# A change to a kernel

A Trainium2 kernel in Tile. Each change is traced through the code before it is run; then its result is given, and at the end why.

## The inputs

From the reference program:

~~~python
D_MODEL = 1024
BATCH = 1
SEQ = 256
DEPTH = 2
GRID_W = 64
CTX_LEN = 256
RET_HEADS = 4
RET_DK = 128
RET_DV = 128
RET_CHUNK = 128
NA_HEADS = 8
NA_DH = 64
NA_WIN_R = 8
NA_WIN_C = 16
NA_QB = NA_WIN_C
NA_KBW = 2 * NA_WIN_C
POOL_SIZES = (2, 4, 8, 16)
POOL_GROUP = D_MODEL // len(POOL_SIZES)
MOE_GROUPS = 4
MOE_PER_GROUP = 8
MOE_EXPERTS = MOE_GROUPS * MOE_PER_GROUP
MOE_HIDDEN = D_MODEL // 2
MOE_TOPK = 2
ROPE_BASE = 10000.0
LN_EPS = 1e-5
N_MOD = 6
DEEPNORM_ALPHA = (2 * DEPTH) ** 0.25
DEEPNORM_BETA = (8 * DEPTH) ** -0.25
RET_QKW = RET_HEADS * RET_DK
RET_VW = RET_HEADS * RET_DV
NA_W = NA_HEADS * NA_DH
MIX_W = RET_VW + NA_W
OFF_RK = 0
OFF_RV = OFF_RK + RET_QKW
OFF_NK = OFF_RV + RET_VW
OFF_NV = OFF_NK + NA_W
KV_COLS = OFF_NV + NA_W
OFF_RQ = KV_COLS
OFF_RG = OFF_RQ + RET_QKW
OFF_NQ = OFF_RG + RET_VW
IN_COLS = OFF_NQ + NA_W
kernel_name = 'hybrid_retention_natten_pool_hmoe_dit'
_drawn_inputs = setup_inputs
def setup_inputs(seed: int = 0) -> dict:
    key = jax.random.key(seed)
    ks = jax.random.split(key, 21)
    f32 = jnp.float32
    def nrm(k, shape, scale):
        return jax.random.normal(k, shape, f32) * scale
    n_ab = (DEPTH + 1) // 2
    n_pool = DEPTH // 2
    base_log_decay = -(5.0 + jnp.arange(RET_HEADS, dtype=f32)) * jnp.log(2.0)
    return {
        'x': nrm(ks[0], (BATCH, SEQ, D_MODEL), 1.0),
        'c': nrm(ks[1], (BATCH, D_MODEL), 1.0),
        'ctx': nrm(ks[2], (BATCH, CTX_LEN, D_MODEL), 1.0),
        'c_ctx': nrm(ks[3], (D_MODEL,), 1.0),
        'w_mod': nrm(ks[4], (DEPTH, D_MODEL, N_MOD * D_MODEL), 0.5 * D_MODEL ** -0.5),
        'b_mod': nrm(ks[5], (DEPTH, N_MOD * D_MODEL), 0.02),
        'ln_g': 1.0 + nrm(ks[6], (DEPTH, 2, D_MODEL), 0.02),
        'ln_b': nrm(ks[7], (DEPTH, 2, D_MODEL), 0.02),
        'ab_w_in': nrm(ks[8], (n_ab, D_MODEL, IN_COLS), D_MODEL ** -0.5),
        'ab_w_out': nrm(ks[9], (n_ab, MIX_W, D_MODEL), DEEPNORM_BETA * MIX_W ** -0.5),
        'ab_log_decay': base_log_decay + nrm(ks[10], (n_ab, 2, RET_HEADS), 0.05),
        'ab_rpb': nrm(ks[11], (n_ab, NA_HEADS, 2 * NA_WIN_R - 1, 2 * NA_WIN_C - 1), 0.1),
        'pool_w': nrm(ks[12], (n_pool, len(POOL_SIZES), POOL_GROUP, POOL_GROUP), DEEPNORM_BETA * POOL_GROUP ** -0.5),
        'pool_scale': 1.0 + nrm(ks[13], (n_pool, D_MODEL), 0.1),
        'moe_w_r1': nrm(ks[14], (DEPTH, D_MODEL, MOE_GROUPS), D_MODEL ** -0.5),
        'moe_b_r1': nrm(ks[15], (DEPTH, MOE_GROUPS), 0.01),
        'moe_w_r2': nrm(ks[16], (DEPTH, MOE_GROUPS, D_MODEL, MOE_PER_GROUP), D_MODEL ** -0.5),
        'moe_b_r2': nrm(ks[17], (DEPTH, MOE_GROUPS, MOE_PER_GROUP), 0.01),
        'moe_w_gate': nrm(ks[18], (DEPTH, MOE_EXPERTS, D_MODEL, MOE_HIDDEN), D_MODEL ** -0.5),
        'moe_w_up': nrm(ks[19], (DEPTH, MOE_EXPERTS, D_MODEL, MOE_HIDDEN), D_MODEL ** -0.5),
        'moe_w_down': nrm(ks[20], (DEPTH, MOE_EXPERTS, MOE_HIDDEN, D_MODEL), DEEPNORM_BETA * MOE_HIDDEN ** -0.5),
    }
def setup_inputs(seed=0):
    import zlib
    import numpy as np
    out = dict(_drawn_inputs(seed))
    spreads = {}
    factors = {'ctx': 2.889,
     'b_mod': 4.933,
     'ab_log_decay': 24.008,
     'ab_rpb': 64.0,
     'pool_scale': 5.708,
     'moe_b_r1': 200.0,
     'moe_b_r2': 47.877}
    for name, (base, spread) in spreads.items():
        noise = np.random.default_rng([zlib.crc32(name.encode()), seed]).standard_normal(out[name].shape)
        drawn = base * np.exp(spread * noise) if base else spread * noise
        out[name] = jnp.asarray(drawn.astype(out[name].dtype))
    for name, factor in factors.items():
        out[name] = (out[name] * factor).astype(out[name].dtype)
    return out
~~~

## The kernel

This version passes the check below. Parts that the changes do not touch are left out, as marked.

~~~python
import math
from contextlib import ExitStack
import numpy as np
import concourse.bass as bass
import concourse.tile as tile
from concourse import mybir
from concourse._compat import with_exitstack
F32 = mybir.dt.float32
I32 = mybir.dt.int32
F32R = mybir.dt.float32r
AF = mybir.ActivationFunctionType
ALU = mybir.AluOpType
AX = mybir.AxisListType
PSUM = bass.MemoryType.PSUM
P = 128
SEQ = 256
D = 1024
NJ = 8
GRID_W = 64
HR = 4
# ... lines 21 to 27 left out
NB = 136
# ... lines 29 to 42 left out
    for tt in range(2):
# ... lines 44 to 80 left out
def kern(ctx: ExitStack, tc: tile.TileContext, x, c, cx, c_ctx, w_mod, b_mod, ln, w_in, w_out,
         log_decay, bias, pool_w, pool_scale, wr, br, w_gate, w_up, w_down, consts, band, out):
    nc = tc.nc
    V, S, G, T = nc.vector, nc.scalar, nc.gpsimd, nc.tensor
    keep = ctx.enter_context(tc.tile_pool(name="keep", bufs=1))
# ... lines 86 to 89 left out
    kc = keep.tile([P, C_END], F32, name="kc")
    h = keep.tile([P, 2, D], F32, name="h")
    tp = keep.tile([P, 2, NJ, P], F32, name="tp")
    one1 = keep.tile([P, 1], F32, name="one1")
    ones = one1.to_broadcast([P, P])
    scc = keep.tile([P, 2, NJ], F32, name="scc")
    rows = keep.tile([P, D], F32, name="rows")
    zb = keep.tile([P, 2], mybir.dt.bfloat16, name="zb")
    bm = keep.tile([96, P], F32, name="bm")
    mods = dpool.tile([2, 6 * D], F32, name="mods")
    fus = dpool.tile([4, 2, D], F32, name="fus")
    ident = kc[:, C_ID:C_ID + P]
# ... lines 102 to 105 left out
    def bc():
        return ring.tile([P, D], F32, tag="bc", name="bc")
    nrow = [0]
    def row_load(src):
        n = src.shape[0]
        r = -(-nrow[0] // n) * n % 4
        nrow[0] = r + n
        G.dma_start(out=rows.rearrange("(g r) n -> g r n", r=32)[r:r + n, 0, :], in_=src)
        return range(r, r + n)
    def row_cast(rs):
        ts = []
        for r in rs:
            t = bc()
            G.partition_broadcast(t, rows[32 * r:32 * r + 1, :], channels=P)
            ts.append(t)
        return ts
    def bvec(src):
        return row_cast(row_load(src))
# ... lines 124 to 133 stand in the diff
            nc.sync.dma_start(out=w[0].rearrange("p (j n) -> p j n", j=NJ), in_=src)
        else:
            for k in range(2):
                nc.sync.dma_start(out=w[k].rearrange("p (j n) -> p j n", j=4), in_=src[:, 4 * k:4 * k + 4])
    def mod_piece(pp, w, L, m, half, col=None, cs=None, summed=False):
        lo = m * D + half * 512
        wj = w if summed else [v[:, 512 * j:512 * j + 512] for v in w for j in range(NJ // len(w))]
        r = 4 * (12 * L + 2 * m + half)
        pm = pp.tile([P, 512], F32, tag="ps", name="pm")
        for g in range(4):
            T.matmul(pm[32 * g:32 * g + 32, 0:P], ident[0:96, r + g:r + g + 1].to_broadcast([96, 32]), bm, start=True, stop=False)
        for j in range(len(wj)):
            cj = ones[:, 0:32] if summed else scc[:, 0, j:j + 1].to_broadcast([P, 32]) if col is None else cs[:, j, :]
            for g in range(4):
                T.matmul(pm[32 * g:32 * g + 32, 0:P], cj, wj[j][:, g * P:g * P + P], start=False, stop=j == len(wj) - 1)
# ... lines 149 to 153 left out
        if col is not None:
            pt = pp.tile([P, 512], F32, tag="ps", name="pt")
            T.transpose(pt[:, 0:P], mr, ident)
            V.tensor_copy(col[:, :, 4 * half:4 * half + 4], pt[:, 0:P].rearrange("p (g s r) -> p s g r", g=4, s=2)[:, :, :, 0])
        else:
            G.dma_start(out=mods[L, lo:lo + 512].rearrange("(g n) -> g n", g=4), in_=mr.rearrange("(g r) n -> g r n", r=32)[:, 0, :])
    def fuse(f, i, L, which, m):
        f = f[0:8, 0:512].rearrange("p (k n) -> p k n", k=4)
        G.dma_start(out=f[:, 0:2, :], in_=ln[L, which].rearrange("k (a b) -> a k b", a=8))
        G.dma_start(out=f[:, 2:4, :], in_=mods[L if which == 0 else L + 1, m * D:(m + 2) * D].rearrange("(k a b) -> a k b", k=2, a=8))
        G.tensor_mul(f[:, 0, :], f[:, 0, :], f[:, 3, :])
        G.tensor_mul(f[:, 1, :], f[:, 1, :], f[:, 3, :])
        G.tensor_add(f[:, 1, :], f[:, 1, :], f[:, 2, :])
        G.dma_start(out=fus[i].rearrange("k (a b) -> a k b", a=8), in_=f[:, 0:2, :])
    def layer_norm(z, g, b, dst, xn=True, done=None, rest=None):
        def as_z(ap, z):
            return ap.rearrange("p (a n) -> p a n", a=2) if len(z.shape) == 3 else ap
# ... lines 171 to 180 stand in the diff
            V.reciprocal(r0, r0)
            S.activation(r0, r0, AF.Sqrt)
            for hf in range(2):
                sl = slice(hf * 512, hf * 512 + 512)
                o, cut = dst(tt, hf)
                z_ = zs[hf]
                if len(z_.shape) == 3:
                    V.scalar_tensor_tensor(out=as_z(o, z_), in0=z_, scalar=mv[:, tt, 0:1], in1=as_z(g[:, sl], z_), op0=ALU.subtract, op1=ALU.mult)
                else:
                    V.scalar_tensor_tensor(out=o, in0=cut(z_), scalar=mv[:, tt, 0:1], in1=cut(g[:, sl]), op0=ALU.subtract, op1=ALU.mult)
            if rest:
                rest(tt, r0)
            for hf in range(0 if rest else 2):
                sl = slice(hf * 512, hf * 512 + 512)
# ... lines 195 to 205 stand in the diff
            zh, yv = h[:, tt, sl], y[tt, hf]
            if gate is not None:
                V.tensor_mul(yv, yv, gate[:, sl])
            if len(yv.shape) == 3:
                z3 = zh.rearrange("p (a n) -> p a n", a=2)
                V.scalar_tensor_tensor(out=z3, in0=z3, scalar=ALPHA, in1=yv, op0=ALU.mult, op1=ALU.add)
            else:
# ... lines 213 to 224 stand in the diff
        return tp[:, tt, 4 * hf:4 * hf + 4, :].rearrange("p j a -> p (j a)"), lambda v: v
    def flat_h(tt, hf):
        return h[:, tt, hf * 512:hf * 512 + 512], lambda v: v
    wgf = w_gate.rearrange("l e d h -> (l e) d h")
    wuf = w_up.rearrange("l e d h -> (l e) d h")
    wdf = w_down.rearrange("l e d h -> (l e) d h")
    slots = {}
    nslot = [0]
    def slot_at(k):
        if k not in slots:
            slots[k] = big_tile("slot")
        return slots[k]
    def slot():
        nslot[0] += 1
        return slot_at((nslot[0] - 1) % NSLOT)
    def expert_parts(eid, cond=None):
        kw = {} if cond is None else {"cond": cond}
        views = []
        def gu(hf):
            wv = slot().rearrange("p (m j n) -> p m j n", m=2, j=4)
            for m, src in ((0, wgf), (1, wuf)):
                s = src[bass.ds(eid, 1)].rearrange("o (p j) n -> p (o j) n", j=NJ)[:, 4 * hf:4 * hf + 4, :]
# ... lines 247 to 258 left out
    with ExitStack() as ax:
        at = ax.enter_context(tc.tile_pool(name="att", bufs=1))
        wk = ax.enter_context(tc.tile_pool(name="attw", bufs=2))
        pp = ax.enter_context(tc.tile_pool(name="attps", bufs=8, space=PSUM))
        def ps():
            return pp.tile([P, 512], F32, tag="ps", name="ps")
        hhi, hlo = [big_tile(f"h{i}", F32R).rearrange("p (j n) -> p j n", j=NJ) for i in range(2)]
# ... lines 266 to 277 left out
        cs = bq[:, 2048:2304].rearrange("p (j r) -> p j r", j=NJ)
        hraw = [t.rearrange("p (j n) -> p j n", j=NJ) for t in (bv_[:, 0:2048], bk[:, 2048:4096])]
        yT = tp.rearrange("p t j a -> p (t j a)").rearrange("p (j n) -> p j n", j=NJ)
        dd = tp.rearrange("p t j a -> p (t j a)").rearrange("p (k t n) -> p k t n", k=4, t=2)
        cc = at.tile([P, 2, NJ], F32, name="cc")
        nc.sync.dma_start(out=cc[:, 0, :], in_=c[0].rearrange("(p j) -> p j", j=NJ))
        nc.sync.dma_start(out=cc[:, 1, :], in_=c_ctx.rearrange("(p j) -> p j", j=NJ))
        ld = at.tile([P, 8], F32, name="ld")
        S.dma_start(out=ld, in_=log_decay[0].rearrange("a b -> (a b)").unsqueeze(0).partition_broadcast(P))
        S.dma_start(out=bm, in_=b_mod.rearrange("l (a b) -> (l a) b", b=P))
        V.memset(one1, 1.0)
        V.memset(zb, 0.0)
        side = []
        def pump(n):
            for _ in range(n):
                if side:
                    side.pop(0)()
        def split(raw, k):
            for i in range(2):
                sl = slice(1024 * i, 1024 * i + 1024)
                S.copy(whi[:, k, sl], raw[:, sl])
                V.tensor_sub(wlo[:, k, sl], raw[:, sl], whi[:, k, sl].bitcast(F32))
# ... lines 300 to 315 left out
        def turn(src, dst, lo, scale):
            def fin():
                pt = ps()
                for hh in range(HR):
                    T.transpose(pt[:, hh * P:hh * P + P], src[:, hh, :], ident)
                S.mul(dst[:, :, lo:lo + P], pt.rearrange("p (h n) -> p h n", h=HR), scale)
            side.append(fin)
        def rope(p, tt, dst, scale):
            p = p.rearrange("p (h d) -> p h d", h=HR)
            co = kc[:, C_COS + 64 * tt:C_COS + 64 * tt + 64].unsqueeze(1).to_broadcast([P, HR, 64])
            si = kc[:, C_SIN + 64 * tt:C_SIN + 64 * tt + 64].unsqueeze(1).to_broadcast([P, HR, 64])
# ... lines 327 to 334 left out
            G.tensor_sub(o[:, :, 0:64], o[:, :, 0:64], a)
            G.tensor_add(o[:, :, 64:128], o[:, :, 64:128], b)
            turn(o, dst, tt * P, scale)
        def rk_out(i, p):
            if i < 2:
                rope(p, i, rkT, 1.0)
            else:
                rt = bc()[:, 0:512]
                S.copy(rt, p)
                turn(rt.rearrange("p (h d) -> p h d", h=HR), rkT, i * P, 1.0)
        rg = tp[:, 0].rearrange("p j a -> p (j a)").rearrange("p (t n) -> p t n", t=2)
        blocks = [
            (0, [tok(t) for t in range(4)], rk_out, (0, 0, 0, 0), (0, 0, 1, 1)),
            (4, [tok(t) for t in range(2)], lambda i, p: rope(p, i, rqT, RET_SCALE), (0, 0), (1, 1)),
            (2, [feat(f, 512) for f in range(4)], lambda i, p: S.copy(nkT[:, i, :], p), (1, 1, 0, 0), (0, 0, 0, 0)),
            (6, [feat(f, 256) for f in range(4)], lambda i, p: S.mul(nqT[:, i, :], p[:, 0:256], 0.125), (0, 0, 0, 0), (0, 0, 0, 0)),
            (3, [tok(t) for t in range(4)], lambda i, p: S.copy(nv[:, i, :], p), (1, 1, 1, 1), (0, 1, 0, 1)),
            (1, [tok(t) for t in range(4)], lambda i, p: S.copy(rv[:, i, :], p), (1, 1, 1, 1), (1, 1, 1, 1)),
            (5, [tok(t) for t in range(2)], lambda i, p: S.activation(rg[:, i, :], p, AF.Silu), (1, 1), (1, 1)),
        ]
        soft, bxs = {}, {}
        def na_scores(f, qt):
            if qt == 0:
                bxs[f] = wk.tile([P, 16, GRID_W], F32, tag="bx", name="bx")
                G.dma_start(out=bxs[f], in_=bias[:, f])
            pr = [ps(), ps()]
            for e in range(2):
                T.matmul(pr[e], nqT[64 * e:64 * e + 64, f, qt * P:qt * P + P], nkT[64 * e:64 * e + 64, f, :], start=True, stop=True)
            for e in range(2):
                s = wk.tile([P, 512], F32, tag="nas", name="nas", bufs=4)
                mx = wk.tile([P, 4], F32, tag="namx", name="namx", bufs=4)
                bf = bxs[f].rearrange("p a b -> p (a b)")
                o = (6 * e + 2 - 2 * qt) * GRID_W
                step = 12 * GRID_W - o
                bv = bf[:, o:o + 256].unsqueeze(1).to_broadcast([P, 2, 256])
                ap_ = [list(a_) for a_ in bv.ap]
                ap_[1][0] = step
# ... lines 372 to 374 left out
                S.activation(s, s, AF.Exp, scale=-1.0, bias=mx[:, 0:1], accum_out=mx[:, 1:2])
                V.reciprocal(mx[:, 2:3], mx[:, 1:2])
                S.mul(s, s, mx[:, 2:3])
                soft[f, qt, e] = s
        def na_trans(f, qt):
            for e in range(2):
                s = soft.pop((f, qt, e))
                pt = ps()
                for k in range(4):
                    T.transpose(pt[:, k * P:k * P + P], s[:, k * P:k * P + P], ident)
                S.copy(pTt[e][:, :, qt * P:qt * P + P], pt.rearrange("p (k n) -> p k n", k=4))
        def na_out(f):
            po = ps()
# ... lines 388 to 406 left out
        def ret_scores(hh):
            for a in range(2):
                p = ps()
# ... lines 410 to 413 left out
        def ret_out(hh):
            if not rpo:
                rpo.extend([ps(), ps()])
# ... lines 417 to 420 left out
        st = at.tile([P, 2, HR, 6], F32, name="st")
        mv = at.tile([P, 2, HR, 2], F32, name="mv")
        rs = at.tile([P, 2, HR], F32, name="rs")
        def ret_norm(tt):
            for hh in range(HR):
                V.bn_stats(out=st[:, tt, hh, :], in_=rpo[tt][:, hh * P:hh * P + P])
                V.bn_aggr(out=mv[:, tt, hh, :], in_=st[:, tt, hh, :])
            V.tensor_scalar(out=rs[:, tt, :], in0=mv[:, tt, :, 1], scalar1=EPS, scalar2=None, op0=ALU.add)
            V.reciprocal(rs[:, tt, :], rs[:, tt, :])
            S.activation(rs[:, tt, :], rs[:, tt, :], AF.Sqrt)
            for hh in range(HR):
                sl = slice(hh * P, hh * P + P)
                V.scalar_tensor_tensor(out=rg[:, tt, sl], in0=rpo[tt][:, sl], scalar=mv[:, tt, hh, 0:1], in1=rg[:, tt, sl],
                                       op0=ALU.subtract, op1=ALU.mult)
                V.tensor_scalar(out=rg[:, tt, sl], in0=rg[:, tt, sl], scalar1=rs[:, tt, hh:hh + 1], scalar2=None, op0=ALU.mult)
        def ret_trans():
            pts = []
            for tt in range(2):
                pts.append(ps())
                for hh in range(HR):
                    T.transpose(pts[tt][:, hh * P:hh * P + P], rg[:, tt, hh * P:hh * P + P], ident)
            for tt in range(2):
                pt = pts[tt].rearrange("p (h n) -> p h n", h=HR)
                S.copy(yy[0][:, 0, 0:4, tt * P:tt * P + P], pt)
                V.tensor_sub(yy[0][:, 1, 0:4, tt * P:tt * P + P], pt, yy[0][:, 0, 0:4, tt * P:tt * P + P].bitcast(F32))
        shs = at.tile([P, 2, 2, NJ], F32, name="shs")
        WO = (2, 3, 0, 1)
        steps = [(0, 0), (1, 0), (0, 1), (1, 1)] + [(n, k) for n in range(2, len(blocks)) for k in range(2)]
        items = [("m", 0, 1, 0), ("m", 0, 0, 0), ("w", 0, 0), ("w", 4, 0), ("m", 0, 1, 1), ("m", 0, 0, 1)]
        mq = [("m", 0, m, hf) for m in range(2, 6) for hf in range(2)] + [("m", 1, m, hf) for m in (0, 1, 2, 5, 3) for hf in range(2)]
        for t in range(2, len(steps)):
            nm = (0, 0, 0, 0, 1, 1, 1, 2, 2, 2, 2, 2, 2, 1)[t]
            items += [("w", blocks[steps[t][0]][0], steps[t][1])] + mq[:nm]
# ... lines 454 to 481 left out
        def take(kind, use):
            it, us = ready.pop(0)
# ... lines 484 to 488 left out
        def mod_sum(us, L, m, hf):
            t1 = wk.tile([P, 512], F32, tag="ms1", name="ms", bufs=MSB)
            for j in range(8):
                w, cj = us[j // 4][:, 512 * (j % 4):512 * (j % 4) + 512], scc[:, 0, j:j + 1]
                if j == 0:
                    V.tensor_scalar(out=t1, in0=w, scalar1=cj, scalar2=None, op0=ALU.mult)
                else:
                    V.scalar_tensor_tensor(out=t1, in0=w, scalar=cj, in1=t1, op0=ALU.mult, op1=ALU.add)
            rs_ = [t1]
            late.append(lambda: mod_piece(pp, rs_, L, m, hf, summed=True))
        def do_mods():
            while late:
                late.pop(0)()
            while ready and ready[0][0][0] == "m":
                take("m", mod_sum)
        def mod_col():
            take("m", lambda us, L, m, hf: mod_piece(pp, us, L, m, hf, col=shs[:, m], cs=cs))
# ... lines 506 to 511 left out
        S.activation(scc, cc, AF.Silu)
        for s in range(2):
            V.tensor_copy(cs[:, :, 16 * s:16 * s + 16], scc[:, s, :].unsqueeze(2).to_broadcast([P, NJ, 16]))
        ee = at.tile([P, 8], F32, name="ee")
        S.activation(ee, ld, AF.Exp)
        ea = at.tile([P, 8], F32, name="ea")
        V.tensor_scalar(out=ea, in0=ee, scalar1=0.5, scalar2=None, op0=ALU.min)
        z = at.tile([P, 8], F32, name="z")
        V.tensor_scalar(out=z, in0=ea, scalar1=-1.0, scalar2=2.0, op0=ALU.mult, op1=ALU.add)
# ... lines 521 to 531 left out
        V.tensor_scalar(out=lg, in0=lg, scalar1=-2.0, scalar2=None, op0=ALU.mult)
        eb = at.tile([P, 8], F32, name="eb")
        V.tensor_scalar(out=eb, in0=ee, scalar1=0.5, scalar2=None, op0=ALU.max)
        V.tensor_scalar(out=eb, in0=eb, scalar1=-1.0, scalar2=1.0, op0=ALU.mult, op1=ALU.add)
        S.activation(eb, eb, AF.Ln)
        big = at.tile([P, 8], I32, name="big")
        V.tensor_scalar(out=big, in0=ee, scalar1=0.5, scalar2=None, op0=ALU.is_ge)
        V.copy_predicated(lg, big, eb)
        lg256 = at.tile([P, 8], F32, name="lg256")
        V.tensor_scalar(out=lg256, in0=lg, scalar1=256.0, scalar2=None, op0=ALU.mult)
        nlg = at.tile([P, 8], F32, name="nlg")
        V.tensor_scalar(out=nlg, in0=lg, scalar1=-1.0, scalar2=None, op0=ALU.mult)
        di = dd[:, 0].bitcast(I32)
        df, dp, dn = dd[:, 1], dd[:, 2], dd[:, 3]
        G.iota(di, pattern=[[-P, 2], [1, SEQ]], base=0, channel_multiplier=-1)
        V.tensor_copy(df, di)
        V.tensor_scalar(out=dp, in0=df, scalar1=0.0, scalar2=None, op0=ALU.max)
        V.tensor_scalar(out=dn, in0=df, scalar1=0.0, scalar2=-1.0, op0=ALU.min, op1=ALU.mult)
        def decay(hh):
            f, b = slice(hh, hh + 1), slice(4 + hh, 5 + hh)
# ... lines 552 to 554 left out
            S.activation(dh[:, 0:2, :], dp, AF.Exp, scale=lg[:, f])
            S.activation(ta, dn, AF.Exp, scale=lg[:, b])
            V.tensor_mul(dh[:, 0:2, :], dh[:, 0:2, :], ta)
            for tt in range(2):
                V.tensor_add(dh[:, tt, tt * P:tt * P + P], dh[:, tt, tt * P:tt * P + P], ident)
            S.activation(dh[:, 2:4, :], df, AF.Exp, scale=lg[:, f], bias=lg256[:, f])
            S.activation(tb, df, AF.Exp, scale=nlg[:, b], bias=lg256[:, b])
            V.tensor_add(dh[:, 2:4, :], dh[:, 2:4, :], tb)
        def to_feat(src, dst):
            for j0 in range(0, NJ, 2):
                pt = ps()
                for j in (j0, j0 + 1):
                    for tt in range(2):
                        T.transpose(pt[:, (j - j0) * 256 + tt * P:(j - j0) * 256 + tt * P + P],
                                    src[:, tt, j * P:j * P + P], ident)
                V.tensor_copy(dst[:, j0:j0 + 2, :], pt.rearrange("p (j n) -> p j n", j=2))
        def modulate(s, hf):
            sl = slice(256 * s, 256 * s + 256)
            raw = hraw[s]
            for j in range(4 * hf, 4 * hf + 4):
                if s:
                    S.activation(raw[:, j, :], raw[:, j, :], AF.Identity, scale=shs[:, 1, s, j:j + 1], bias=shs[:, 0, s, j:j + 1])
                else:
                    V.tensor_scalar(out=raw[:, j, :], in0=raw[:, j, :], scalar1=shs[:, 1, s, j:j + 1], scalar2=shs[:, 0, s, j:j + 1],
                                    op0=ALU.mult, op1=ALU.add)
                S.copy(hhi[:, j, sl], raw[:, j, :])
                V.tensor_sub(hlo[:, j, sl], raw[:, j, :], hhi[:, j, sl].bitcast(F32))
# ... lines 582 to 589 left out
        acc = {n: [None] * len(blocks[n][1]) for n in range(len(blocks))}
        def step(t, some=None):
            n, k = steps[t]
            _, outs, way, *pumps = blocks[n]
            for i in some or range(len(outs)):
                if k == 0:
                    acc[n][i] = ps()
                outs[i](acc[n][i], k, parts_of(t % 2))
                if k:
                    way(i, acc[n][i])
                pump(pumps[k][i])
        step(0, (0, 1))
        to_feat(hx, hraw[1])
        modulate(1, 0)
        step(1)
        step(0, (2,))
        mod_col()
        mod_col()
        step(0, (3,))
# ... lines 609 to 613 left out
        for t in range(2, len(steps)):
            step(t)
            if t + 2 < len(steps):
# ... lines 617 to 628 left out
        yy.append(big_tile("yy", F32R).rearrange("p (k j n) -> p k j n", k=2, j=NJ))
# ... lines 630 to 637 left out
        for j in range(4, 8):
            S.copy(yy[0][:, 0, j, :], yT[:, j, :])
            V.tensor_sub(yy[0][:, 1, j, :], yT[:, j, :], yy[0][:, 0, j, :].bitcast(F32))
        m1 = [(4, 0, 7), (4, 1, 8)]
        for m, hf, k in m1[:2]:
# ... lines 643 to 647 left out
        gf, bf = bvec(fus[0])
        ret_norm(0)
        ret_norm(1)
        ys = {(tt, hf): ps() for tt in range(2) for hf in range(2)}
        for k in range(4):
            w = [v[:, k % 2, :].rearrange("p (j n) -> p j n", j=2) for v in (whi, wlo)]
            for tt in range(2):
                for hf in range(2):
                    js = [2 * WO[k], 2 * WO[k] + 1]
                    three(ys[tt, hf], [[yy[0][:, i, j, tt * P:tt * P + P] for i in range(2)] for j in js],
# ... lines 658 to 662 left out
        for m, hf, k in m1[2:]:
# ... lines 664 to 666 left out
        for m, hf, k in m1[:2]:
            mod_piece(pp, [slot_at(k)], 1, m, hf)
        layer_norm(add_h(ys, gate), gf, bf, perm_dst)
        gate = mod_bc(0, 5)
    mo = ctx.enter_context(tc.tile_pool(name="mo", bufs=1))
    pa = ctx.enter_context(tc.tile_pool(name="accps", bufs=1, space=PSUM))
    pp = ctx.enter_context(tc.tile_pool(name="mops", bufs=ROT, space=PSUM))
    def ps():
        return pp.tile([P, 512], F32, tag="ps", name="ps")
    gate4 = mo.tile([P, 256], F32, name="gate4")
    def quarters(gate):
        for g in range(4):
            r = slice(32 * g, 32 * g + 32)
            G.tensor_copy(gate4[r, :], gate[r, g * 256:g * 256 + 256])
        return gate4
    zero = zb[:, 0:1].to_broadcast([P, P])
    alphai = mo.tile([P, P], F32, name="alphai")
    G.tensor_scalar(out=alphai, in0=ident, scalar1=ALPHA, scalar2=None, op0=ALU.mult)
    def several(n, shape, name):
        return turns([mo.tile(shape, F32, name=f"{name}{i}") for i in range(n)])
# ... lines 687 to 690 left out
            at_[0] += 1
            return ts[at_[0] % n]
        return nxt
    se_t = several(2, [P, 2, 32], "se")
    wse_t = several(2, [P, 2, 4, 32], "wse")
    xg_t = several(1, [P, 256], "xg")
    xT_t = several(2, [P, 256], "xT")
    ct_t = several(2, [P, 2, P], "ct")
    z_t = several(1, [P, 512], "zst")
    def xT_r():
        return z_t()[:, 0:256]
    def ct_r():
        return z_t()[:, 256:512].rearrange("p (t n) -> p t n", t=2)
    sg_t = several(1, [P, P], "sg")
# ... lines 705 to 710 stand in the diff
    y_t = turns([stages[0][:, 256 * i:256 * i + 256] for i in range(2)])
    def acc_tile():
        return pa.tile([P, 2048], F32, tag="acc", name="acc").rearrange("p (g t n) -> p g t n", g=4, t=2)
    def acc_half(acc):
        return lambda tt, hf: acc[:, 2 * hf:2 * hf + 2, tt, :]
    def route(L, mid):
        lgt = mo.tile([P, 2, 36], F32, tag="lgt", name="lgt")
        for tt in range(2):
            tT = []
            for j0 in (0, 4):
                pt = ps()
                for j in range(4):
                    T.transpose(pt[:, j * P:j * P + P], tp[:, tt, j0 + j, :], ident)
                tT.append(s_t())
# ... lines 725 to 732 stand in the diff
        used = [0]
        def t_(shape):
            n = math.prod(shape)
            v = rt[:, used[0]:used[0] + n]
            used[0] += n
            if len(shape) == 1:
                return v
            ax = " ".join("abcd"[:len(shape)])
            return v.rearrange(f"p ({ax}) -> p {ax}", **dict(zip("abcd", shape)))
        def rank(v, n, lo):
            cm, eq, rk = t_([2, n, n]), t_([2, n, n]), t_([2, n])
            li = v.unsqueeze(3).to_broadcast([P, 2, n, n])
            lj = v.unsqueeze(2).to_broadcast([P, 2, n, n])
            V.tensor_tensor(out=eq, in0=lj, in1=li, op=ALU.is_equal)
            V.tensor_mul(eq, eq, kc[:, lo:lo + n * n].rearrange("p (a b) -> p a b", a=n).unsqueeze(1).to_broadcast([P, 2, n, n]))
# ... lines 748 to 751 left out
        lg4 = lgt[:, :, 0:4]
        mx = t_([2])
        V.tensor_reduce(out=mx, in_=lg4, axis=AX.X, op=ALU.max)
        ex4 = t_([2, 4])
        V.tensor_tensor(out=ex4, in0=lg4, in1=mx.unsqueeze(2).to_broadcast([P, 2, 4]), op=ALU.subtract)
        S.activation(ex4, ex4, AF.Exp)
        gh = t_([2, 4])
        V.tensor_scalar(out=gh, in0=rank(lg4, 4, C_LT4), scalar1=0.0, scalar2=None, op0=ALU.is_equal)
        gt_ = t_([2])
        V.tensor_reduce(out=gt_, in_=ex4, axis=AX.X, op=ALU.add)
        V.reciprocal(gt_, gt_)
        sel, l8 = t_([2, 8]), t_([2, 8, 4])
        V.tensor_tensor(out=l8, in0=lgt[:, :, 4:36].rearrange("p t (g e) -> p t e g", g=4),
                        in1=gh.unsqueeze(2).to_broadcast([P, 2, 8, 4]), op=ALU.mult)
        V.tensor_reduce(out=sel, in_=l8, axis=AX.X, op=ALU.add)
        v1, v2, tv = t_([2]), t_([2]), t_([2, 8])
        V.tensor_reduce(out=v1, in_=sel, axis=AX.X, op=ALU.max)
        rk8 = rank(sel, 8, C_LT8)
        o1, o2 = t_([2, 8]), t_([2, 8])
        V.tensor_scalar(out=o2, in0=rk8, scalar1=1.0, scalar2=None, op0=ALU.is_equal)
        V.tensor_mul(tv, o2, sel)
        V.tensor_reduce(out=v2, in_=tv, axis=AX.X, op=ALU.add)
        V.tensor_sub(v2, v2, v1)
        e2 = t_([2])
        S.activation(e2, v2, AF.Exp)
        V.tensor_scalar(out=o1, in0=rk8, scalar1=0.0, scalar2=None, op0=ALU.is_equal)
# ... lines 778 to 780 left out
        V.tensor_tensor(out=AW[:, 0], in0=gh.unsqueeze(3).to_broadcast([P, 2, 4, 8]),
                        in1=o12.unsqueeze(2).to_broadcast([P, 2, 4, 8]), op=ALU.mult)
        def a_(k, tt):
            return AW[:, k, tt].rearrange("p a b -> p (a b)")
        pr = ps()
# ... lines 786 to 788 left out
        vs = mo.tile([P, 2, 2, 4], F32, tag="vs", name="vs")
        V.scalar_tensor_tensor(out=vs[:, 0], in0=pr[:, 0:8].rearrange("p (t e) -> p t e", t=2), scalar=1.0, in1=AW[:, 0, :, 0, 0:4],
                               op0=ALU.add, op1=ALU.mult)
        V.tensor_scalar(out=vs[:, 0], in0=vs[:, 0], scalar1=-1.0, scalar2=None, op0=ALU.add)
        w1, w2, ws, wb = t_([2]), t_([2]), t_([2, 8]), t_([2, 8])
        V.tensor_scalar(out=w1, in0=e2, scalar1=1.0, scalar2=None, op0=ALU.add)
# ... lines 795 to 797 left out
        V.tensor_tensor(out=ws, in0=o1, in1=w1.unsqueeze(2).to_broadcast([P, 2, 8]), op=ALU.mult)
        V.tensor_tensor(out=wb, in0=o2, in1=w2.unsqueeze(2).to_broadcast([P, 2, 8]), op=ALU.mult)
        V.tensor_add(ws, ws, wb)
        V.tensor_tensor(out=AW[:, 1], in0=gh.unsqueeze(3).to_broadcast([P, 2, 4, 8]),
                        in1=ws.unsqueeze(2).to_broadcast([P, 2, 4, 8]), op=ALU.mult)
        V.tensor_copy(vs[:, 1], AW[:, 1, :, 0, 0:4])
        def sort():
            pc = ps()
# ... lines 806 to 809 left out
            prk = ps()
# ... lines 811 to 813 left out
            pat = ps()
            for k in range(2):
                for tt in range(2):
                    T.transpose(pat[0:32, (2 * k + tt) * P:(2 * k + tt) * P + P], a_(k, tt), ident)
            keyr = mo.tile([32, 32], F32, tag="keyr", name="keyr")
            V.scalar_tensor_tensor(out=keyr, in0=pc[0:32, 0:32], scalar=32.0, in1=kc[0:32, C_KROW:C_KROW + 32], op0=ALU.mult, op1=ALU.add)
            ccol = mo.tile([32, 64], F32, tag="ccol", name="ccol")
            V.tensor_copy(ccol[:, 0:32], pc[0:32, 32:33].to_broadcast([32, 32]))
            V.tensor_scalar(out=ccol[:, 32:64], in0=kc[0:32, C_KCOL + 1:C_KCOL + 2].to_broadcast([32, 32]), scalar1=float(L * NE), scalar2=None, op0=ALU.add)
            keyc = mo.tile([32, 1], F32, tag="keyc", name="keyc")
            V.scalar_tensor_tensor(out=keyc, in0=ccol[:, 0:1], scalar=32.0, in1=kc[0:32, C_KCOL:C_KCOL + 1], op0=ALU.mult, op1=ALU.add)
            gtm = mo.tile([32, 32], F32, tag="gtm", name="gtm")
            V.tensor_scalar(out=gtm, in0=keyr, scalar1=keyc, scalar2=None, op0=ALU.is_gt)
            posc = mo.tile([32, 1], F32, tag="posc", name="posc")
            V.reduce_sum(out=posc, in_=gtm, axis=AX.X)
            pm = mo.tile([32, 32], F32, tag="pm", name="pm")
            V.tensor_scalar(out=pm, in0=iota[0:32, 0:32], scalar1=posc, scalar2=None, op0=ALU.is_equal)
            yield
            pi = ps()
# ... lines 833 to 837 left out
            V.scalar_tensor_tensor(out=vt, in0=prk[0:32, 0:256].rearrange("p (t n) -> p t n", t=2), scalar=1.0, in1=awt[:, 0], op0=ALU.add, op1=ALU.mult)
            V.tensor_scalar(out=vt, in0=vt, scalar1=-1.0, scalar2=None, op0=ALU.add)
            pv = ps()
# ... lines 841 to 843 left out
            vw = mo.tile([P, 2, 2, 32], F32, tag="vw", name="vw")
            V.tensor_copy(vw, pv[:, 0:128].rearrange("p (k t n) -> p k t n", k=2, t=2))
            ci = mo.tile([32, 65], I32, tag="ci", name="ci")
# ... lines 847 to 852 left out
    def gather(vw, p, k):
# ... lines 854 to 856 left out
        for tt in range(2):
            V.tensor_scalar(out=se[:, tt, :], in0=io, scalar1=vw[:, 0, tt, p:p + 1], scalar2=None, op0=ALU.is_equal)
        for tt in range(2):
            V.tensor_scalar(out=wse[:, tt], in0=io.unsqueeze(1).to_broadcast([P, 4, 32]), scalar1=vw[:, 0, tt, p:p + 1],
                            scalar2=vw[:, 1, tt, p:p + 1], op0=ALU.is_equal, op1=ALU.mult)
        pg = ps()
        for tt in range(2):
# ... lines 864 to 869 left out
    def flip(xg, wse, xT_t=xT_t, ct_t=ct_t):
        pc = ps()
        for tt in range(2):
            T.transpose(pc[:, tt * P:tt * P + P], wse[:, tt].rearrange("p q t -> p (q t)"), ident)
        ct = ct_t()
        S.copy(ct, pc[:, 0:256].rearrange("p (t n) -> p t n", t=2))
        pt = ps()
        for a in range(2):
            T.transpose(pt[:, a * P:a * P + P], xg[:, a * P:a * P + P], ident)
        xT = xT_t()
        V.tensor_copy(xT, pt[:, 0:256])
        return xT, ct
    def gate_up(ws):
        return lambda j: ws[j // 4][:, :, j % 4, :]
    def hidden(wj, xT, js=range(NJ)):
        pu = ps()
        for i, j in enumerate(js):
            w = wj(j)
            lt = xT[:, (j % 2) * P + 32 * (j // 2):(j % 2) * P + 32 * (j // 2) + 32]
            for g in range(4):
                T.matmul(pu[32 * g:32 * g + 32, 0:256].rearrange("p (m n) -> p m n", m=2), lt,
                         w[:, :, 128 * g:128 * g + 128], start=i == 0, stop=i == NJ - 1)
        sg = sg_t()
        S.activation(sg, pu[:, 0:P], AF.Silu)
# ... lines 894 to 904 stand in the diff
        for q in range(4):
            w = wq(q)
            for g in range(4):
                T.matmul(py[32 * g:32 * g + 32, 0:256], hTt[:, 32 * q:32 * q + 32], w[:, g * 256:g * 256 + 256], start=q == 0, stop=q == 3)
        V.tensor_mul(ysb, py[:, 0:256], gate)
    def scatter(ct, ysb, acc, last=False):
        for tt in range(2):
            for g in range(4):
                r = slice(32 * g, 32 * g + 32)
                T.matmul(acc[:, g, tt, :], ct[r, tt, :], ysb[r, :], start=False, stop=last and tt == 1)
    def over(L, vw, ci, p, k, acc, gate, ysb):
        e = G.value_load(ci[0:1, 32 + p:33 + p], min_val=L * NE, max_val=L * NE + NE - 1)
        xT, ct = flip(*gather(vw, p, k), xT_r, ct_r)
        def up(j):
            w = staged[:, 512:1536].rearrange("p (m n) -> p m n", m=2)
            for m, src in ((0, wgf), (1, wuf)):
                G.dma_start(out=w[:, m:m + 1, :], in_=src[bass.ds(e, 1)].rearrange("o (p j) n -> p (o j) n", j=NJ)[:, j:j + 1, :])
            return w
        def dn(q):
            w = staged[:, 512:1536]
            G.dma_start(out=w.unsqueeze(1), in_=wdf[bass.ds(e, 1)].rearrange("o (g p) n -> p (o g) n", p=P)[:, q:q + 1, :])
            return w
        hTt = flip_h(hidden(up, xT), hT_r)
        down(dn, hTt, gate, ysb)
        scatter(ct, ysb, acc)
    ORDER = [0, 1, 2, 12, 13, 3, 14, 26, 15, 4, 16, 27, 17, 5, 18, 28, 19, 6, 20, 29, 21, 7, 22, 30, 23, 8, 24, 31, 25, 11, 10, 9]
    OVER_AT = 20
    def max_chunks(p):
        if p < NSTATIC:
            return 8
        return -(-min(256, 512 // (p - NSTATIC + 1)) // 32)
    def moe(L, pre, gate, hooks, mid=None):
        vs, sort = route(L, mid)
        acc = acc_tile()
        for g in range(4):
            T.matmul(acc[:, g].rearrange("p t n -> p (t n)"), zero, zb[:, 0:1].to_broadcast([P, 512]), start=True, stop=False)
        loaded = {p: pre[p] for p in range(NSTATIC)}
# ... lines 942 to 947 stand in the diff
            if nxt[0] == len(seq):
                return None
            p = seq[nxt[0]]
            nxt[0] += 1
            e = nc.sync.value_load(ci[0:1, 32 + p:33 + p], min_val=L * NE, max_val=L * NE + NE - 1)
            n_ = nc.sync.value_load(ci[0:1, p:p + 1], min_val=0, max_val=256)
            parts, loaded[p] = expert_parts(e, cond=n_ > 0)
            for q in parts[:2]:
                q()
            return parts[2]
        def rest(p, n, k):
            with tc.If(n > 32 * k):
                over(L, vw, ci, p, k, acc, gate, spare)
                if k + 1 < max_chunks(p):
                    rest(p, n, k + 1)
        runs = [(i, p, k, k + 1 == PIECES[p]) for i, p in enumerate(ORDER) for k in range(PIECES[p])]
        nx = flip(*gather(vs, 0, 0))
        for r, (i, p, k, final) in enumerate(runs):
            ws = loaded[p]
            xT, ct = nx
            if r == 0:
                next(sort)
            hg = hidden(gate_up(ws), xT)
            if r == 0:
                vw, ci = next(sort)
            if r + 1 < len(runs):
                _, pn, kn, _ = runs[r + 1]
                g = gather(vs if pn < NSTATIC else vw, pn, kn)
            hTt = flip_h(hg)
            if r + 1 < len(runs):
                nx = flip(*g)
            last = None
            if final:
                last = more()
# ... lines 982 to 993 stand in the diff
                        T.matmul(acc[:, g, tt, :], alphai, h[:, tt, g * 256:g * 256 + 256], start=False, stop=False)
            if i == OVER_AT:
                spare = y_t()
                with tc.If(nc.values_load(ci[0:1, 64:65], min_val=0, max_val=256) > 0, preferred_fallthrough_block=False):
                    for p_ in ORDER:
                        if max_chunks(p_) > PIECES[p_]:
                            rest(p_, count(p_), PIECES[p_])
        return acc
# ... lines 1002 to 1008 stand in the diff
        G.tensor_mul(f3[:, 0, :], f3[:, 0, :], f3[:, 1, :])
        G.dma_start(out=fus[3, 0].rearrange("(a b) -> a b", a=8), in_=f3[:, 0, :])
        fuse(bc(), 1, 0, 1, 0)
# ... lines 1012 to 1017 stand in the diff
    def mid0():
        for m, hf, k in m1[2:]:
            mod_piece(pp, [slot_at(k)], 1, m, hf)
        for q in pre_parts[5:]:
            q()
    lnr = []
    acc = moe(0, pre, quarters(gate), {3: hook0, 7: hook0b}, mid0)
    gf, bf, gate2 = lnb
    bw = slot().rearrange("p (a b) -> p a b", a=2)
    nc.sync.dma_start(out=bw[:, 0, 0:8 * NB], in_=band.rearrange("p a b c -> p (a b c)"))
    nc.sync.dma_start(out=bw[:, 1, :].rearrange("p (x n) -> p x n", x=8),
                      in_=pool_w[0].rearrange("g (b p) n -> p (g b) n", p=P))
    bd = bw[:, 0, 0:8 * NB].rearrange("p (t g n) -> p t g n", t=2, g=4)
    pw = bw[:, 1, :].rearrange("p (g b n) -> p g b n", g=4, b=2)
    hm = tp.rearrange("p t j a -> p t (j a)")
    parts, pre = [], []
    for e in range(NSTATIC):
        p_, v_ = expert_parts(NE + e)
        parts += p_
        pre.append(v_)
    for q in parts[:8]:
        q()
    pzs = [ps() for g in range(4)]
    for pz in pzs:
        T.matmul(pz, zero, zb[:, 0:1].to_broadcast([P, 512]), start=True, stop=False)
    def windows(src, tt, last):
        for cb in range(8):
            n0 = (cb % 2) * 256 + tt * (SEQ - NB)
# ... lines 1046 to 1073 stand in the diff
    layer_norm(acc_half(acc), gf, bf, flat_h, xn=False,
               done=lambda tt: nc.sync.dma_start(out=out[0, tt * P:tt * P + P, :], in_=h[:, tt, :]))
RET_SCALE = 128 ** -0.5
def arrays_of(inputs):
    a = {k: np.ascontiguousarray(v) for k, v in inputs.items()}
    k, band = make_consts()
    w1 = a.pop('moe_w_r1')
    w2 = a.pop('moe_w_r2')
    b1 = a.pop('moe_b_r1')
    b2 = a.pop('moe_b_r2')
    wr = np.concatenate([w1, w2.transpose(0, 2, 1, 3).reshape(2, D, 32)], axis=2)
    br = np.concatenate([b1, b2.reshape(2, 32)], axis=1)
    return [('x', a['x']), ('c', a['c']), ('ctx', a['ctx']), ('c_ctx', a['c_ctx']), ('w_mod', a['w_mod']),
            ('b_mod', a['b_mod']), ('ln', np.stack([a['ln_g'], a['ln_b']], axis=2)), ('ab_w_in', a['ab_w_in']),
            ('ab_w_out', a['ab_w_out']), ('ab_log_decay', a['ab_log_decay']), ('ab_rpb', lay_bias(a['ab_rpb'])),
            ('pool_w', a['pool_w']), ('pool_scale', a['pool_scale']),
            ('wr', np.ascontiguousarray(wr.reshape(2, P, NJ, 36))), ('br', np.ascontiguousarray(br)),
            ('moe_w_gate', a['moe_w_gate']), ('moe_w_up', a['moe_w_up']), ('moe_w_down', a['moe_w_down']),
            ('consts', k), ('band', band)]
_OUTS = [((1, SEQ, D), 'float32')]
# ... lines 1094 to 1107 left out
~~~

## The check

Each version is built for the chip and then run in the instruction-level simulator with its race detector on. The run must end, and the outputs must be finite and agree with the reference within bounds. A version can fail by a data race, a semaphore race, a deadlock, NaN or inf, wrong values, a read of memory that it has not written, or a refusal by the build. The simulator fills memory that was never written with NaN and refuses most reads of bytes that still belong to an earlier tile. Tile gives a tile its slot at its first write; tiles of one tag take their slots in the order in which the code first writes them, while other ready work may be reordered; a deadlock over slots is found when the kernel is built.

## Change 1, to the kernel above

~~~diff
--- before.py
+++ after.py
@@ -124,10 +124,10 @@
     def mod_bc(L, m):
         return bvec(mods[L:L + 1, m * D:(m + 1) * D])[0]
     wrt = keep.tile([P, NJ, 36], F32, name="wrt")
-    brt = keep.tile([P, 36], F32, name="brt")
+    brt = keep.tile([36, 1], F32, name="brt")
     def router_weights(L):
         G.dma_start(out=wrt, in_=wr[L])
-        G.dma_start(out=brt, in_=br[L:L + 1, :].partition_broadcast(P))
+        G.dma_start(out=brt, in_=br[L].rearrange("(p n) -> p n", n=1))
     def mod_load(w, L, m, half):
         src = w_mod[L, :, m * D + half * 512:m * D + half * 512 + 512].rearrange("(p j) n -> p j n", j=NJ)
         if len(w) == 1:
@@ -171,10 +171,17 @@
         st = keep.tile([P, 2, 2, 6], F32, tag="lnst", name="lnst")
         mv = keep.tile([P, 2, 2], F32, tag="lnmv", name="lnmv")
         rs = keep.tile([P, 2, 2], F32, tag="lnrs", name="lnrs")
+        zz = {}
+        def stats(tt):
+            zz[tt] = [z(tt, hf) for hf in range(2)]
+            for hf in range(2):
+                V.bn_stats(out=st[:, tt, hf, :], in_=zz[tt][hf])
         for tt in range(2):
-            zs = [z(tt, hf) for hf in range(2)]
-            for hf in range(2):
-                V.bn_stats(out=st[:, tt, hf, :], in_=zs[hf])
+            if tt not in zz:
+                stats(tt)
+            if rest and not tt:
+                stats(1)
+            zs = zz[tt]
             V.bn_aggr(out=mv[:, tt, :], in_=st[:, tt, :, :].rearrange("p a b -> p (a b)"))
             r0, r1 = rs[:, tt, 0:1], rs[:, tt, 1:2]
             V.tensor_scalar(out=r0, in0=mv[:, tt, 1:2], scalar1=EPS, scalar2=None, op0=ALU.add)
@@ -195,11 +202,12 @@
                 o, cut = dst(tt, hf)
                 V.scalar_tensor_tensor(out=o, in0=o, scalar=r0, in1=cut(b[:, sl]), op0=ALU.mult, op1=ALU.add)
             if xn:
-                V.scalar_tensor_tensor(out=r1, in0=mv[:, tt, 0:1], scalar=-1.0, in1=r0, op0=ALU.mult, op1=ALU.mult)
+                end = V.scalar_tensor_tensor(out=r1, in0=mv[:, tt, 0:1], scalar=-1.0, in1=r0, op0=ALU.mult, op1=ALU.mult)
                 for hf in range(2):
                     S.activation(as_z(h[:, tt, hf * 512:hf * 512 + 512], zs[hf]), zs[hf], AF.Identity, scale=r0, bias=r1)
             if done:
                 done(tt)
+        return end if xn else None
     def add_h(y, gate=None):
         def z(tt, hf):
             sl = slice(hf * 512, hf * 512 + 512)
@@ -213,12 +221,12 @@
                 V.scalar_tensor_tensor(out=zh, in0=zh, scalar=ALPHA, in1=yv, op0=ALU.mult, op1=ALU.add)
             return zh
         return z
-    def finish_h(L, which, eng, rs=None):
+    def finish_h(L, which, rs=None, w=1024):
         g, b = row_cast(row_load(ln[L, which]) if rs is None else rs)
-        for tt in range(2):
-            e = eng[tt] if type(eng) is tuple else eng
-            e.tensor_mul(h[:, tt, :], h[:, tt, :], g)
-            e.tensor_add(h[:, tt, :], h[:, tt, :], b)
+        def step(f, t, tt, sl):
+            f(h[:, tt, sl], h[:, tt, sl], t[:, sl])
+        return [lambda f=f, t=t, tt=tt, n=n: step(f, t, tt, slice(n, n + w))
+                for tt in range(2) for f, t in ((V.tensor_mul, g), (V.tensor_add, b)) for n in range(0, D, w)]
     def perm_dst(tt, hf):
         return tp[:, tt, :, 64 * hf:64 * hf + 64].rearrange("p j a -> p a j"), lambda v: v.rearrange("p (a j) -> p a j", j=NJ)
     def flat(tt, hf):
@@ -705,6 +713,7 @@
     hg_t = several(1, [P, P], "hg")
     hT_t = several(1, [P, P], "hTt")
     hT_r = several(1, [P, P], "hTr")
+    tick = mo.tile([1, 1], F32, name="tick")
     staged = mo.tile([P, 1536], F32, name="ysb")
     stages = [staged[:, 512 * i:512 * i + 512] for i in range(3)]
     s_t = turns(stages)
@@ -725,8 +734,12 @@
                 S.copy(tT[-1], pt)
             pl = ps()
             for j in range(NJ):
-                T.matmul(pl[:, 0:36], tT[j // 4][:, (j % 4) * P:(j % 4) * P + P], wrt[:, j, :], start=j == 0, stop=j == NJ - 1)
-            V.tensor_add(lgt[:, tt, :], pl[:, 0:36], brt)
+                T.matmul(pl[0:36, 0:P], wrt[:, j, :], tT[j // 4][:, (j % 4) * P:(j % 4) * P + P], start=j == 0, stop=j == NJ - 1)
+            lT = sg_t()[0:36, :]
+            S.activation(lT, pl[0:36, 0:P], AF.Identity, bias=brt)
+            pl = ps()
+            T.transpose(pl[:, 0:36], lT, ident[0:36, 0:36])
+            V.tensor_copy(lgt[:, tt, :], pl[:, 0:36])
         if mid:
             mid()
         rt = bc()
@@ -894,11 +907,12 @@
         hg = hg_t()
         V.tensor_mul(hg, sg, pu[:, P:2 * P])
         return hg
+    anchor = [None]
     def flip_h(hg, hT_t=hT_t):
         ph = ps()
         T.transpose(ph[:, 0:P], hg, ident)
         hTt = hT_t()
-        V.tensor_copy(hTt, ph[:, 0:P])
+        anchor[0] = V.tensor_copy(hTt, ph[:, 0:P])
         return hTt
     def down(wq, hTt, gate, ysb):
         py = ps()
@@ -942,6 +956,7 @@
         seq = ORDER
         nxt = [NSTATIC]
         vw, ci = None, None
+        todo = []
         def count(p):
             return nc.values_load(ci[0:1, p:p + 1], min_val=0, max_val=256)
         def more():
@@ -982,12 +997,17 @@
             ysb = y_t()
             down(lambda q: ws[2][:, q, :], hTt, gate, ysb)
             scatter(ct, ysb, acc, last=r + 1 == len(runs))
+            if todo:
+                with tc.issue_after(anchor[0].ins):
+                    todo.pop(0)()
             if not final:
                 continue
             if last:
                 last()
             if i in hooks:
-                hooks[i]()
+                now = G.tensor_copy(tick, hTt[0:1, 0:1])
+                with tc.issue_after(now.ins):
+                    todo = todo + (hooks[i]() or [])
             if i == 10:
                 for tt in range(2):
                     for g in range(4):
@@ -1002,7 +1022,7 @@
     lnb = []
     def hook0():
         router_weights(1)
-        finish_h(0, 0, G)
+        steps = finish_h(0, 0, w=512)
         f3 = bc()[0:8, 0:256].rearrange("p (k n) -> p k n", k=2)
         G.dma_start(out=f3[:, 0, :], in_=mods[1, 2 * D:3 * D].rearrange("(a b) -> a b", a=8))
         G.dma_start(out=f3[:, 1, :], in_=pool_scale[0].rearrange("(a b) -> a b", a=8))
@@ -1012,6 +1032,7 @@
         fuse(bc(), 2, 1, 0, 3)
         lnb.extend(bvec(fus[1]))
         lnb.extend(bvec(fus[3, 0:1]))
+        return steps
     def hook0b():
         lnr.append(row_load(fus[2]))
         lnr.append(row_load(ln[0, 1]))
@@ -1046,28 +1067,32 @@
             T.matmul(pzs[cb // 2][:, n0:n0 + NB], src[:, cb * P:cb * P + P], bd[:, tt, cb // 2, :], start=False, stop=last and cb % 2 == 1)
     for tt in range(2):
         windows(bf, tt, False)
-    layer_norm(acc_half(acc), gf, bf, flat, rest=lambda tt, r0: S.mul(bd[:, tt], bd[:, tt], r0))
+    end = layer_norm(acc_half(acc), gf, bf, flat, rest=lambda tt, r0: S.mul(bd[:, tt], bd[:, tt], r0))
     for tt in range(2):
         windows(hm[:, tt], tt, tt == 1)
-    V.tensor_mul(pw, pw, gate2.rearrange("p (g n) -> p g n", g=4).unsqueeze(2).to_broadcast([P, 4, 2, 256]))
-    finish_h(0, 1, V, lnr[1])
+    with tc.issue_after(end.ins):
+        V.tensor_mul(pw, pw, gate2.rearrange("p (g n) -> p g n", g=4).unsqueeze(2).to_broadcast([P, 4, 2, 256]))
+        for f in finish_h(0, 1, lnr[1]):
+            f()
     g2, b2 = row_cast(lnr[0])
     zT = [s_t(), s_t(), s_t(), z_t()]
     for g in range(4):
         S.copy(zT[g], pzs[g])
     acc = acc_tile()
+    acc = acc.rearrange("p g t n -> p (g t n)").rearrange("p (t n) -> p t n", t=2)
     for tt in range(2):
         for g in range(4):
             for b in range(2):
-                T.matmul(acc[:, g, tt, :], zT[g][:, b * 256 + tt * P:b * 256 + tt * P + P], pw[:, g, b, :], start=b == 0, stop=b == 1)
-    ys = {(tt, hf): acc_half(acc)(tt, hf) for tt in range(2) for hf in range(2)}
+                T.matmul(acc[:, tt, g * 256:g * 256 + 256], zT[g][:, b * 256 + tt * P:b * 256 + tt * P + P], pw[:, g, b, :], start=b == 0, stop=b == 1)
+    ys = {(tt, hf): acc[:, tt, hf * 512:hf * 512 + 512] for tt in range(2) for hf in range(2)}
     for q in parts[8:]:
         q()
     layer_norm(add_h(ys), g2, b2, perm_dst)
     lnb = []
     def hook1():
-        finish_h(1, 0, G)
+        steps = finish_h(1, 0, w=512)
         lnb.extend(bvec(ln[1, 1]))
+        return steps
     gate = quarters(mod_bc(1, 5))
     acc = moe(1, pre, gate, {3: hook1})
     gf, bf = lnb
~~~

### Trace

1. The diff, hunk by hunk.
- `brt` becomes [36, 1], loaded from `br[L]` as a column.
- `layer_norm`: statistics move into `stats(tt)`; with `rest`, tile 1's `bn_stats` is traced early. It returns `end`.
- `finish_h` returns closures on V instead of running on `eng`; `g, b` still come from ring tag "bc".
- New `tick` [1, 1] in `mo`.
- `route`: matmul operands swapped, output `pl[0:36, 0:P]`, bias through ScalarE into `sg_t()`, a PE transpose into a new "ps" tile, a copy to `lgt`.
- `anchor`, `todo`, `issue_after` in `moe`; hooks return steps.
- Pool layer: `issue_after(end.ins)`; `acc` laid out as (t, g, n) instead of (g, t, n).
- `hook1` returns steps.

2. Router operands. `wrt[:, j, :]` is [128, 36] stationary and `tT` [128, 128] is moving, so the output is [36 logits, 128 tokens] from partition 0, 128 fp32 columns in one bank. The contraction stays over the same 128 partitions as the old line. `start=j == 0` clears the bits of the two quadrants written. `brt` is a [36, 1] fp32 SBUF pointer operand on partitions 0..35, matching `lT`. The DMA writes `br[L][p]` to partition p, which is logit p.

3. Router transpose. `lT = sg_t()[0:36, :]` is written whole by the activation before `T.transpose` reads it. In [36, 128], identity [36, 36], out [128, 36] fp32: shapes agree. The single `sg` tile is rewritten for tt=1 and later by `hidden`, all accesses on one tile with tracked write-after-read. Each tt now takes four "ps" tiles; each has its reader traced before the next tile's first write, so rotation does not close a cycle. The logits equal the old ones up to summation rounding.

4. `stats`. With `rest` set, tt=0 runs `stats(0)` then `stats(1)`; tt=1 finds `zz[1]`. There `z` is `acc_half(acc)`, a pure view, so the early call has no side effect. Without `rest`, `stats(tt)` runs at its old place, so `add_h` still updates `h` once per half. `st[:, tt]` slices are disjoint.

5. `end`. The call `layer_norm(acc_half(acc), gf, bf, flat, rest=...)` leaves `xn=True`, so `end` is tt=1's VectorE instruction. The block adds edges from later VectorE instructions back to an earlier one, in trace order. `finish_h(0, 1, lnr[1])` with w=1024 gives four closures: mul and add for tt=0, mul and add for tt=1, all called at once. That is the old work on the old engine.

6. Does `todo` drain before `h` is read? `finish_h(0, 0, w=512)` gives 2 tt × 2 ops × 2 halves = 8 closures, ordered mul, mul, add, add per tt; the defaults `f=f, t=t, tt=tt, n=n` bind them. The hook fires on the final run of i=3, after that run's pop. One closure pops per run. i=4..10 give seven runs if every `PIECES` is 1, and the `alphai` matmuls at i == 10 read `h[:, tt, g * 256:...]` after the seventh pop; the eighth closure (add b, tt=1, columns 512..1023) would then come too late. With one extra piece among p = 13, 3, 14, 26, 15, 4, 16 all eight pop in time. `PIECES` is defined in lines left out, so this stays open.

7. Lifetime of `g, b`. In `hook0` these two "bc" tiles now stay live while `f3`, two `fuse` tiles and three `lnb` tiles are first written: eight tiles. The `fuse` and `f3` tiles release within the hook; `g, b` release once the VectorE steps run. A waiting GpSimd write holds up the later first writes of tag "bc" and whatever depends on it; other ready work may go on. The ring's `bufs` is left out, so no cycle can be shown. `tick` reads `hTt[0:1, 0:1]` in SBUF, written by `flip_h` in the same run, which is legal for GpSimd.

8. New `acc` layout in banks. `acc_tile()` is [128, 2048] fp32, 8 KiB per partition, four banks of 512 columns. The new output is at column tt·1024 + g·256:
- tt=0: g=0 at 0..255 and g=1 at 256..511 (bank 0); g=2, g=3 in bank 1.
- tt=1: g=0, 1 in bank 2; g=2, 3 in bank 3.

Do two groups in one bank break each other? Order in bank 0: g=0 b=0 (start), g=0 b=1 (stop), g=1 b=0 (start), g=1 b=1 (stop). The Trainium skill, "PSUM — Partial Sum Buffer", states that `first_mm` clears the written-bits of the whole bank but not the data, and that matmuls complete in program order. g=1's start arrives after g=0 is finished, and nothing accumulates onto g=0's columns afterwards. All 128 partitions and all 2048 columns are overwritten by a start matmul. The sums stand.

9. Column meaning. `ys[tt, hf] = acc[:, tt, hf * 512:hf * 512 + 512]` holds g=2hf, 2hf+1, features hf·512 onward, matching `h[:, tt, sl]`. It is 2-D, so `add_h` takes the `else` branch: `scalar_tensor_tensor(out=zh, in0=zh, scalar=ALPHA, in1=yv)`, one PSUM input. `gate` is None there. `z` returns `zh`, 2-D as before.

10. Bank collision. VectorE reads banks 0 and 1 for tt=0 while TensorE may still write banks 2 and 3: different banks. Each read of bank (tt, hf) covers all its 512 columns, so it depends on both groups that write that bank. The next `acc_tile()` in `moe(1, ...)` uses tag "acc" with one slot and gets it after the four reads.

11. Steps against the `tc.If` at i == 20. Pops continue each run, so all eight are traced by i=11 at the latest, before the conditional block. For layer 1, `hook1` holds `g, b` and two `lnb` tiles, four "bc" tiles. `hook0b` returns None, and `or []` covers that; `todo + []` keeps the pending steps. The last writers of `h` before the steps are the preceding `layer_norm` activations, already traced. No other printed line in `moe` reads `h`; the source operand of `gather` is left out.

12. Weighing. The printed lines show legal router operands, correct PSUM grouping and no unordered access. The riskiest new access is the pair of start-flagged groups per bank in `acc`, closed by `start=b == 0, stop=b == 1` inside the g loop. Two possible faults rest on unseen constants: a late eighth step if every `PIECES` for i=4..10 is 1 (wrong values), and a slot deadlock if the "bc" ring is too shallow. Neither is certain from what is printed. The forecast is a pass, with wrong values as the next likeliest outcome.

Verdict before the run: it passes the check (chance of passing: 66 in 100).

### Result

The version passed the check. It also gave the right result on a Trainium2 chip.

## Why change 1 passed

A near version failed with a data race:

~~~text
PsumBankConflict: PSUM bank conflict (core 0): PE WRITE(acc_2466) and the earlier PE WRITE(acc_2466) both use PSUM bank 2, partitions 0-31, and nothing orders them: the earlier instruction is PE instruction #1402 and engine PE is only synchronized with PE instructions through #1395. PSUM collision: two Tensor Engine matmuls from different row tiles (stationary operands at SBUF partitions 32 and 0, tiling mode 32x128) write the same PSUM bank quadrant (partitions 0-127 and 0-127) without ordering. The PE array runs different row tiles of one tiling mode concurrently; on trn2 this is NRT error 1004 (PSUM_COLLISION) at 4 or more fp32 columns per matmul and silently wrong sums at 1-2 columns.
[cut]
~~~

From that version to this one (the hunks that bear on the fault; 3 others are left out):

~~~diff
--- before.py
+++ after.py
@@ -713,9 +720,7 @@
     y_t = turns([stages[0][:, 256 * i:256 * i + 256] for i in range(2)])
     def acc_tile():
-        return pa.tile([P, 2048], F32, tag="acc", name="acc").rearrange("p (t n) -> p t n", t=2)
+        return pa.tile([P, 2048], F32, tag="acc", name="acc").rearrange("p (g t n) -> p g t n", g=4, t=2)
     def acc_half(acc):
-        return lambda tt, hf: acc[:, tt, hf * 512:hf * 512 + 512]
-    def acc_part(acc, tt, g):
-        return acc[:, tt, g * 256:g * 256 + 256]
+        return lambda tt, hf: acc[:, 2 * hf:2 * hf + 2, tt, :]
     def route(L, mid):
         lgt = mo.tile([P, 2, 36], F32, tag="lgt", name="lgt")
@@ -918,8 +923,8 @@
         V.tensor_mul(ysb, py[:, 0:256], gate)
     def scatter(ct, ysb, acc, last=False):
-        for turn in range(2):
+        for tt in range(2):
             for g in range(4):
-                r, tt = slice(32 * g, 32 * g + 32), (g + turn) % 2
-                T.matmul(acc_part(acc, tt, g), ct[r, tt, :], ysb[r, :], start=False, stop=last and turn == 1)
+                r = slice(32 * g, 32 * g + 32)
+                T.matmul(acc[:, g, tt, :], ct[r, tt, :], ysb[r, :], start=False, stop=last and tt == 1)
     def over(L, vw, ci, p, k, acc, gate, ysb):
         e = G.value_load(ci[0:1, 32 + p:33 + p], min_val=L * NE, max_val=L * NE + NE - 1)
@@ -1076,9 +1080,10 @@
         S.copy(zT[g], pzs[g])
     acc = acc_tile()
+    acc = acc.rearrange("p g t n -> p (g t n)").rearrange("p (t n) -> p t n", t=2)
     for tt in range(2):
         for g in range(4):
             for b in range(2):
-                T.matmul(acc_part(acc, tt, g), zT[g][:, b * 256 + tt * P:b * 256 + tt * P + P], pw[:, g, b, :], start=b == 0, stop=b == 1)
-    ys = {(tt, hf): acc_half(acc)(tt, hf) for tt in range(2) for hf in range(2)}
+                T.matmul(acc[:, tt, g * 256:g * 256 + 256], zT[g][:, b * 256 + tt * P:b * 256 + tt * P + P], pw[:, g, b, :], start=b == 0, stop=b == 1)
+    ys = {(tt, hf): acc[:, tt, hf * 512:hf * 512 + 512] for tt in range(2) for hf in range(2)}
     for q in parts[8:]:
         q()
~~~

`acc` has two kinds of TensorE writers. The pool-layer matmuls take `zT[g]` over all 128 partitions, as the `zero` and `alphai` matmuls in `moe` take theirs. `scatter` takes `ct[r, tt, :]` with `r = slice(32 * g, 32 * g + 32)`, one row tile per g. The Trainium skill, "PSUM — Partial Sum Buffer", states that two row tiles of one tiling mode writing one bank × quadrant collide; the message agrees.

The near version put the (t, n) layout into `acc_tile()` itself. `acc_part(acc, tt, g)` starts at column tt·1024 + g·256, so g=0 and g=1 share a bank. With `tt = (g + turn) % 2`, turn 0 sends g=1 to column 1280 and turn 1 sends g=0 to column 1024, both in bank 2. That fits the message (bank 2, stationary partitions 32 and 0), so these two are likely the pair.

Here `acc_tile()` keeps `"p (g t n) -> p g t n"`, as in the kernel before the change, so `acc[:, g, tt, :]` lies in bank g and each bank sees one row tile. The new view is the local line `acc = acc.rearrange("p g t n -> p (g t n)")...`, written only by full-array matmuls, with `start=b == 0, stop=b == 1` closing g=0 before g=1 starts in bank 0.

The trace in hindsight. No step's conclusion is false, though the old layout already put two start-flagged groups (tt=0 and tt=1 of one g) in each bank, so step 12's pair is new only in its columns. Step 8 decided it: its banks (tt·1024 + g·256) and its group order hold. It closed only the written-bits question; no step noted that the pool matmuls use all 128 rows, nor that `scatter`'s row tiles stay on the unchanged (g, t, n) view, which is what the near version broke. Step 6 rested on the left-out `PIECES`: the right values make it likely that all eight closures pop before the `alphai` matmuls. Step 7 rested on the left-out ring depth: the build found no slot deadlock. Step 11 left the source of `gather` unseen.

To carry over. When a PSUM accumulator is given a new column layout, list every matmul that writes through that view and map its output to a bank. Where stationary operands are 32-partition slices at different start partitions, check that no two such row tiles land in one bank.
